# A change to a kernel

A Trainium2 kernel in raw Bass. Each change is traced through the code before it is run; then its result is given, and at the end why.

## The inputs

From the reference program:

~~~python
D_MODEL = 2048
BATCH = 1
SEQ = 256
DEPTH = 1
HEAD_DIM = 64
MIX_WIDTH = D_MODEL
SWA_WIDTH = 3 * MIX_WIDTH // 8
SWA_HEADS = SWA_WIDTH // HEAD_DIM
SWA_KV_HEADS = SWA_HEADS // 3
SWA_GROUP = SWA_HEADS // SWA_KV_HEADS
WINDOW = 128
SWA_BLOCK = 128
REL_BUCKETS = 32
REL_MAX_DIST = 128
GLA_WIDTH = 3 * MIX_WIDTH // 8
GLA_HEADS = 4
GLA_DV = GLA_WIDTH // GLA_HEADS
GLA_DK = GLA_DV // 2
GLA_LOWRANK = 16
GLA_CHUNK = 64
GATE_NORMALIZER = 16.0
GATE_LOG_MIN = -1.0
SB_WIDTH = MIX_WIDTH - SWA_WIDTH - GLA_WIDTH
SB_HEADS = SB_WIDTH // HEAD_DIM
SB_BLOCK = 128
D_FF = 4 * D_MODEL
RMS_EPS = 1e-6
NEG_INF = -1e30
PROJ_SIZES = (
    SWA_WIDTH, SWA_KV_HEADS * HEAD_DIM, SWA_KV_HEADS * HEAD_DIM,
    GLA_HEADS * GLA_DK, GLA_HEADS * GLA_DK, GLA_WIDTH, GLA_WIDTH, GLA_LOWRANK,
    SB_WIDTH, SB_WIDTH, SB_WIDTH,
)
PROJ_WIDTH = sum(PROJ_SIZES)
CTX_LEN = 256
GRID_W = 64
N_MIXERS = 3
MIXER_NA = 0
MIXER_GMLP = 1
MIXER_CONV = 2
NA_HEADS = 16
WIN_H = 8
WIN_W = 16
def setup_inputs(seed=0):
    out = dict(first_inputs(seed))
    for name, value in second_inputs(seed + 1).items():
        if name != "x":
            out[name + "_2"] = value
    return out
def setup_inputs(seed=0):
    import zlib
    import numpy as np
    out = dict(_drawn_inputs(seed))
    spreads = {}
    factors = {'swa_sinks': 4.052,
     'gla_gate_b': 4.154,
     'gla_norm': 3.685,
     'sb_out_norm': 2.789,
     'norm_mix_g_2': 8.0,
     'b_ada_2': 3.089,
     'na_q_g_2': 8.0,
     'na_k_g_2': 8.0,
     'na_rpb_2': 8.0,
     'ffn_conv_b_2': 27.274,
     'norm_ffn_g_2': 5.202}
    for name, (base, spread) in spreads.items():
        noise = np.random.default_rng([zlib.crc32(name.encode()), seed]).standard_normal(out[name].shape)
        drawn = base * np.exp(spread * noise) if base else spread * noise
        out[name] = __import__('jax').numpy.asarray(drawn.astype(out[name].dtype))
    for name, factor in factors.items():
        out[name] = (out[name] * factor).astype(out[name].dtype)
    return out
~~~

## The kernel

This version passes the check below. Parts that the changes do not touch are left out, as marked.

~~~python
import math
from contextlib import ExitStack, contextmanager
import numpy as np
import concourse.bass as bass
from concourse import mybir
F32 = mybir.dt.float32
F32R = mybir.dt.float32r
ACT = mybir.ActivationFunctionType
ALU = mybir.AluOpType
AXX = mybir.AxisListType.X
P = 128
S = 256
RT = S // P
D = 2048
KC = D // P
HD = 64
SWA_W = 768
DK, DV, LR, CH = 96, 192, 16, 64
SB_W = 512
NH, NHD = 16, 128
GRID, WIN_W = 64, 16
FFN = 5504
# ... lines 23 to 29 left out
PANELS_IN = [
# ... lines 31 to 35 left out
RING = 4
# ... lines 37 to 51 left out
NCONST = _at
def shape_constants():
# ... lines 54 to 65 left out
    first = np.clip(qc - WIN_W // 2, 0, GRID - WIN_W)
# ... lines 67 to 78 left out
C_ADAB, C_GATEB, C_CONV = 114, 210, 214
NCOLS = C_CONV + 4 * 2 * FC
# ... lines 81 to 84 left out
TURN_AT = [0, KC, 2 * KC, 3 * KC, 4 * KC, 6 * KC]
OT_AT = 5 * KC
FIRST_TERMS = {7: range(16, 19), 8: range(19, 23), 9: range(23, 27), 10: range(27, 30), 11: range(30, 32)}
class Steps:
    def __init__(self, eng, sem):
        self.eng, self.sem, self.n, self.turns = eng, sem, 0, []
    def mark(self, ins):
        ins.then_inc(self.sem, 1)
        self.n += 1
    def wait(self, back=0):
        value = self.n - back
        for var, per in self.turns:
            value = var * per + value
        self.eng.wait_ge(self.sem, value)
    def done(self, ins):
        self.mark(ins)
        self.wait()
# ... lines 102 to 105 left out
        at = self.n
# ... lines 107 to 112 left out
def program(nc, t, out):
    ctx = ExitStack()
    with ctx:
        def sb(name, shape, dt=F32):
            return ctx.enter_context(nc.sbuf_tensor(name, shape, dt))
        def sem(name):
            return ctx.enter_context(nc.semaphore(name))
# ... lines 120 to 124 left out
        both = act2.rearrange("p h k t -> p h (k t)")
# ... lines 126 to 131 left out
        cols = sb("cols", [P, NCOLS])
        mods = sb("mods", [P, 96])
# ... lines 134 to 144 left out
        with nc.sbuf_tensor("cst", [P, NCONST], F32) as cst, nc.sbuf_tensor("arena", [P, 17152], F32) as arena:
# ... lines 146 to 152 left out
        ps = ctx.enter_context(nc.psum_tensor("ps", [P, 8, 512], F32))
        G = [ps[:, 0:2, :], ps[:, 2:4, :]]
        Gf = [g.rearrange("p a b -> p (a b)") for g in G]
        X = [ps[:, 4 + b, :] for b in range(4)]
# ... lines 157 to 162 left out
        def area(first, *shape):
            n = int(np.prod(shape))
            v = arena[:, first:first + n]
            if len(shape) == 1:
                return v
            names = "abcd"[:len(shape)]
            return v.rearrange(f"p ({' '.join(names)}) -> p {' '.join(names)}",
                               **{names[i]: shape[i] for i in range(len(shape) - 1)})
        ident, ones = C("ident"), C("ones")
# ... lines 172 to 188 left out
        xs = area(0, RT, D)
# ... lines 190 to 196 left out
        nfin = area(11008, D)
        ctxr = area(13056, RT, D)
# ... lines 199 to 206 left out
        pT = area(8448, 2, 512)
        nsq = area(9472, 1024)
        nrs = area(10496, 1024)
# ... lines 210 to 217 stand in the diff
        cvt = area(6144, 1024)
        zz = [area(7168 + 1024 * q, 1024) for q in range(2)]
        negsink, sink = stat[:, 0:12], stat[:, 12:24]
        smax, snm, sden, ses = (stat[:, 24 + 24 * i:48 + 24 * i] for i in range(4))
        ssum, rstd = stat[:, 120:132], stat[:, 132:144]
        mss, mrs = stat[:, 144:156], stat[:, 156:168]
# ... lines 224 to 229 stand in the diff
        unit_used = sem("unit_used")
        drained = [sem("drained0"), sem("drained1")]
        act_step, dve_step, pool_step = sem("act_step"), sem("dve_step"), sem("pool_step")
# ... lines 233 to 238 left out
        a_f = sem("a_f")
        ss_a, rstd_ok, turned, a_hi, a_lo = (sem(n) for n in ("ss_a", "rstd_ok", "turned", "a_hi", "a_lo"))
# ... lines 241 to 243 left out
        w_s, w_t, w_nm, w_p, w_tr, w_pt, w_o, w_out_ok = (sem("swa_" + n) for n in
            ("scores", "logits", "max", "exp", "turned", "pt", "pv", "out"))
# ... lines 246 to 263 left out
        eh_ok = sem("eh_ok")
        n_eh, n_s, n_t, n_nm, n_p, n_pn, n_tr, n_pt, n_o, n_oc = (sem("na_" + n) for n in
# ... lines 266 to 272 stand in the diff
        D0_IN, D1_IN = 10, 6
        D_OUT = (D0_IN + 2, D1_IN + 2)
        D_MLP = (D_OUT[0] + 16, D_OUT[1] + 16)
        D_NA = (D_MLP[0], D_MLP[1] + 8)
        D_WO = (D_NA[0] + 2, D_NA[1] + 2)
        D_F1 = (D_WO[0] + 12, D_WO[1] + 12)
# ... lines 279 to 299 left out
        def _(sp):
            def load(u0, j, dst, src):
                if not (isinstance(u0, int) and u0 + j < RING):
                    sp.wait_ge(lo_done, u0 + (j - RING + 1))
                sp.dma_start(dst, src).then_inc(raw_full[j % RING], 16)
            def wide(u0, j, w, src, kk=2):
                dst = raw[:, j % RING, :].rearrange("p (k n) -> p k n", n=512)[:, 0:kk, 0:w]
                load(u0, j, dst, src)
            x_rows = t["x"].rearrange("b (r p) d -> p (b r) d", p=P)
            sp.dma_start(ident, t["consts"][:, 0:P]).then_inc(ident_in, 16)
# ... lines 310 to 313 left out
            for n, (name, c0, w) in enumerate(PANELS_IN):
                for j in range(8):
                    u = 8 * n + j
                    if name == "BV0":
                        if u >= RING:
                            sp.wait_ge(lo_done, u - RING + 1)
                        dst = raw[:, j % RING, :].rearrange("p (k n) -> p k n", n=512)
                        sp.dma_start(dst[:, :, 0:LR], w_in[:, 2 * j:2 * j + 2, 3584:3600]).then_inc(lr_ok[j % RING], 16)
# ... lines 322 to 327 left out
                    if u == 3:
                        sp.dma_start(cst[:, P:], t["consts"][:, P:]).then_inc(cst_in, 16)
# ... lines 330 to 360 left out
            with sp.Fori(1, 9) as i:
                for j in range(12):
                    first = (D, 0, 2 * D)[j // 4]
# ... lines 364 to 384 left out
            for j in range(16):
                c0 = 5120 + (j // 8) * FFN
# ... lines 387 to 396 left out
            for r in range(RT):
                sp.wait_ge(x_done, 4 + r)
                sp.dma_start(out_rows[:, r, 1536:D], x[:, r, 1536:D]).then_inc(stored, 16)
            sp.wait_ge(stored, 80)
        @block.gpsimd
        def _(pool):
# ... lines 403 to 406 left out
            pool.dma_start(sink, bass.AP(t["swa_sinks"].tensor, 0, [[0, P], [1, 12]])).then_inc(small_in, 16)
            pool.dma_start(gw[0:LR, :], t["gla_gate_w"][0]).then_inc(small_in, 16)
            own.wait()
# ... lines 410 to 433 left out
            pool.dma_start(bias_dram, bass.AP(bias_row.tensor, 0, [[0, P], [1, 12 * S]])).then_inc(ft_out, 16)
            pool.wait_ge(ft_out, 16)
            pool.wait_ge(turned, 8)
# ... lines 437 to 449 left out
            for n in (0, 3, 1, 2):
                pool.wait_ge(turned, 8 + (EARLY if n in (0, 3) else 8))
# ... lines 452 to 454 left out
            def ada_load(s, e, wait=True):
                if wait:
# ... lines 457 to 463 left out
            pool.dma_start(nfin, bass.AP(t["norm_final"].tensor, 0, [[0, P], [1, D]])).then_inc(nf_in, 16)
# ... lines 465 to 468 left out
            def turn(e, off):
                n = (3, 4, 5).index(e)
                pool.wait_ge(a_lo, TURN_AT[e] + 2)
                for at in range(1, 8):
                    pool.wait_ge(a_hi, TURN_AT[e] + 2 * at + 2)
                    pool.wait_ge(a_f, KC * n + 2 * at + 2)
                    k = slice(2 * at, 2 * at + 2)
                    pool.tensor_tensor(alo[:, k, off:off + S], turned_f[:, at % 2],
                                       ahi[:, k, off:off + S].bitcast(F32), ALU.subtract).then_inc(a_lo, 2)
            def turn_lo(e, at):
                s = 8 * (e - 3) + at
                pool.wait_ge(a_hi, TURN_AT[3] + 2 * s + 2)
                pool.wait_ge(a_f, 2 * s + 2)
                if e == 3:
                    for c in range(2):
                        pool.tensor_tensor(ctx_rows(1, 2 * at + c, 0, S), turned_c[:, at % 2, c],
                                           ctx_rows(0, 2 * at + c, 0, S).bitcast(F32), ALU.subtract).then_inc(a_lo, 1)
                else:
                    ks = slice(2 * at, 2 * at + 2)
                    pool.tensor_tensor(alo[:, ks, S:2 * S], turned_f[:, at % 2], ahi[:, ks, S:2 * S].bitcast(F32), ALU.subtract)\
                        .then_inc(a_lo, 2)
# ... lines 490 to 517 left out
            for c in range(14):
                pool.wait_ge(a_hi, OT_AT + c + 1)
                pool.tensor_tensor(alo[:, c, S:2 * S], oT[:, c, :], ahi[:, c, S:2 * S].bitcast(F32), ALU.subtract)\
                    .then_inc(a_lo, 1)
# ... lines 522 to 524 left out
        def _(act):
# ... lines 526 to 535 left out
            def split(u0, j, w=1024, extra=None):
# ... lines 537 to 545 left out
                act.activation(a, b, ACT.Copy).then_inc(hi_done, 1)
            def turn(e, off, gain, shift=None, order=range(8), at_=range(8)):
                for at in at_:
                    act.wait_ge(turned, 8 * e + at + 1)
                    for c in range(2):
# ... lines 551 to 553 left out
                        act.activation(ahi[:, k, off:off + S], z, ACT.Identity, scale=gain(k), bias=b).then_inc(a_hi, 1)
# ... lines 555 to 575 left out
            def evac_in(n):
# ... lines 577 to 585 left out
                elif name in ("BR0", "BR1", "BV0", "BV1"):
# ... lines 587 to 589 left out
                    c0 = 384 * int(name[2])
# ... lines 591 to 600 left out
            def swa(part, s):
# ... lines 602 to 611 left out
                elif part == "swa_b":
# ... lines 613 to 616 left out
                    act.activation(swp[:, s % 2, 0:k], X[2][:, 0:k], ACT.Copy).then_inc(w_pt, 1)
            def gla_a(n):
                if n == 0:
# ... lines 620 to 623 left out
                    own.wait()
# ... lines 625 to 635 left out
                if n == 1:
                    act.wait_ge(gla["turn"], 2)
                    for r in range(RT):
                        act.activation(kend[:, r, :], X[2 + r][:, 0:4 * DK], ACT.Copy).then_inc(gla["kend"], 1)
                if n in (2, 3):
# ... lines 641 to 643 left out
                    act.activation(m, ps[:, 4:6, 0:384], ACT.Copy).then_inc(gla["ic"], 1)
# ... lines 645 to 678 left out
            for m in range(8 * len(PANELS_IN)):
# ... lines 680 to 682 left out
                if n < len(PANELS_IN):
                    name, _, w = PANELS_IN[n]
# ... lines 685 to 725 left out
            def mlp_up(g):
                with own.loop(0, 2, 4) as i:
                    for j in range(4, 20):
# ... lines 729 to 734 left out
                        if j % 8 == 3:
# ... lines 736 to 739 left out
                            act.activation(ahi[:, bass.ds(i * 8 + 4 * q, 4), S:2 * S],
                                           sqr.rearrange("p (c t) -> p c t", t=S), ACT.Copy).then_inc(hid_a, 1)
# ... lines 742 to 756 left out
            act.activation(ctxr[:, 0, :], ctxr[:, 0, :], ACT.Copy, scale=rstd[:, 10:11]).then_inc(ctx_ok, 1)
            mlp_up(3)
            junk_a = X[2]
            def final_squares(n):
                cs = slice(512 * n, 512 * n + 512)
                act.wait_ge(drained[n % 2], D_MLP[n % 2] - 1 + n // 2)
# ... lines 763 to 767 left out
            def turn_step(e, at):
                act.wait_ge(turned, 8 * e + at + 1)
                if e == 3 and at == 0:
                    act.wait_ge(coef_ok, 2)
                for c in range(2):
                    k = 2 * at + c
                    z = (ps[:, 2 + at % 2, :] if e == 3 else X[at % 4])[:, c * S:c * S + S]
                    if e == 3:
                        act.activation(ctx_rows(0, k, 0, S), z, ACT.Identity, scale=coefs[:, 16 + k:17 + k],
                                       bias=modc[:, k:k + 1]).then_inc(a_hi, 1)
                    else:
                        act.activation(own_rows(0, k, 0, S), z, ACT.Identity, scale=coefs[:, k:k + 1],
                                       bias=mods[:, k:k + 1]).then_inc(a_hi, 1)
# ... lines 781 to 793 left out
            def scale_piece(c, dst, src, by):
                cs = slice(512 * c, 512 * c + 512)
                act.activation(dst[:, 0, cs], src[:, 0, cs], ACT.Copy, scale=by).then_inc(xs_a, 1)
# ... lines 797 to 808 left out
            own.done(act.activation(frms[:, 2, :], fsum[:, 0:2], ACT.Ln, scale=1.0 / D, bias=EPS))
# ... lines 810 to 812 left out
            act.activation(ones_r[:, :], ones, ACT.Copy)
# ... lines 814 to 819 left out
            def attend_a(i, m, lag=0):
                if not lag:
                    attend_exp(i, m)
                if 1 <= m - lag <= 4:
                    T = m - 1 - lag
                    a = i * 4 + (T - 4)
                    act.wait_ge(n_tr, a + (1 + AHEAD))
                    act.wait_ge(n_o, a + (AHEAD - 1))
# ... lines 828 to 833 stand in the diff
                act.wait_ge(n_norm, i * 3 + ((1 if r == 2 else 0) + AHEAD))
                act.activation(v, X[2], ACT.Ln, scale=1.0 / NHD, bias=EPS).then_inc(n_rs, 1)
                act.wait_ge(n_rs, i * 6 + (2 * r + 1 + AHEAD))
                act.activation(v, v, ACT.Exp, scale=-0.5).then_inc(n_rs, 1)
            def na_turn(i, first):
                u0 = i * 12 + U_NA
                for m in range(12):
                    if not (first and m == 0):
                        split(u0, m + 3)
                    if m == 0 and not first:
                        act.wait_ge(unit_used, u0)
                        act.activation(vv, Gf[1].rearrange("p (c t) -> p c t", t=S), ACT.Copy).then_inc(drained[1], 1)
                    if not first:
                        attend_a(i, m)
                    if m == 4:
                        act.wait_ge(unit_used, u0 + 4)
                        act.activation(nsq, Gf[0], ACT.Square)
                        act.activation(nsq_hi[:, :], Gf[0], ACT.Square).then_inc(n_sqa, 1)
# ... lines 852 to 859 stand in the diff
                    if m == 8:
                        act.wait_ge(unit_used, u0 + 8)
                        act.activation(nsq[:, 0:512], X[0], ACT.Square)
# ... lines 863 to 868 stand in the diff
            def heads_hi(chunks):
                for c in chunks:
                    act.wait_ge(n_oc, AHEAD + (NH - 2 if c < NH - 2 else NH))
                    act.activation(ahi[:, c, S:2 * S], oT[:, c, :], ACT.Copy).then_inc(a_hi, 1)
            act.wait_ge(unit_used, U_WO)
            heads_hi(range(4))
            act.activation(vv, Gf[1].rearrange("p (c t) -> p c t", t=S), ACT.Copy).then_inc(drained[1], 1)
# ... lines 876 to 881 left out
                    heads_hi((2 * m + 4, 2 * m + 5))
            heads_hi((14, 15))
# ... lines 884 to 889 stand in the diff
                    for r in range(RT):
                        own.done(act.activation(junk_w, x[:, r, 512 * n:512 * n + 512], ACT.Square,
                                                accum_out=psq[:, r, n:n + 1]))
# ... lines 893 to 900 stand in the diff
            act.sem_inc(psq2_ok, 1)
            act.wait_ge(mean_ok, 1)
            own.done(act.activation(frms[:, 1, :], frms[:, 0, :], ACT.Ln, scale=1.0 / D, bias=EPS))
# ... lines 904 to 906 left out
            g_ffn, b_ffn = (lambda k: coefs[:, 32 + k:33 + k]), (lambda k: mods[:, 48 + k:49 + k])
# ... lines 908 to 920 left out
            def conv_copy(pair, q, nc_, used):
                act.wait_ge(unit_used, used)
                act.activation(zz[q][:, 0:S * nc_].rearrange("p (c t) -> p c t", t=S), Z[q][:, 0:nc_, S:2 * S], ACT.Copy)                    .then_inc(z_half, 1)
            def conv_a(pair, q, nc_, summed):
                act.wait_ge(drained[q], summed)
                dst = (held, cvt)[q]
                act.wait_ge(f_h, pair * 3 + AHEAD)
                for c in range(nc_):
                    at = C_CONV + q * FC + c
                    ins = act.activation(dst[:, S * c:S * c + S], zz[q][:, S * c:S * c + S], ACT.Identity,
# ... lines 931 to 937 left out
            def hidden_hi(pair, n_local, nc_, down):
                act.wait_ge(unit_used, down)
                act.wait_ge(f_h, pair * 3 + (AHEAD + 1))
                act.activation(ahi[:, bass.ds(n_local * 4, nc_), S:2 * S],
                               cvt[:, 0:S * nc_].rearrange("p (c t) -> p c t", t=S), ACT.Copy).then_inc(f_h, 1)
# ... lines 943 to 952 left out
            with act.Fori(0, 2) as g:
                with act.Fori(0, 4) as n:
                    conv_pair(g * 4 + n, n, g * 96 + n * 16 + U_FFN, 4, [g * 6 + n + D_WO[q] for q in range(2)], g * 96 + U_FFN)
# ... lines 956 to 964 left out
        def _(dve):
# ... lines 966 to 970 left out
            def split(u0, j, w=1024):
# ... lines 972 to 974 left out
                if w < 1024:
                    a, b, c = (v.rearrange("p (k n) -> p k n", n=512)[:, 0:2, 0:w] for v in (a, b, c))
# ... lines 977 to 983 stand in the diff
                        k = 2 * order[at] + c
                        z = X[at % 4][:, c * S:c * S + S]
                        hi = f(ahi[:, k, off:off + S])
                        if shift:
                            dve.tensor_scalar(turned_f[:, at % 2, c, :], z, gain(k), shift(k), ALU.mult, ALU.add)\
                                .then_inc(a_f, 1)
                        else:
                            dve.scalar_tensor_tensor(out=alo[:, k, off:off + S], in0=z, scalar=gain(k), in1=hi,
                                                     op0=ALU.mult, op1=ALU.subtract).then_inc(a_lo, 1)
# ... lines 993 to 997 left out
            def rstd_diagonal():
                dve.wait_ge(rstd_ok, 1)
                for r in range(RT):
                    ins = dve.tensor_scalar(dg[:, P * r:P * r + P], ident, rstd[:, r:r + 1], None, ALU.mult)
                ins.then_inc(dg_ok, 1)
            dve.wait_ge(colT, 1)
            dve.tensor_copy(cols[:, 0:16], Gf[1][:, 0:16]).then_inc(cols_ok, 1)
            dve.wait_ge(cols_ok, 1)
            split(0, 0, 384)
            for at in range(8):
                turn(0, 0, lambda k: cols[:, k:k + 1], at_=(at,))
                for j in ((), (1, 2), (3,), (4,), (5,), (6,), (7,), ())[at]:
                    split(0, j, 384)
            def conditions():
                cc = cols[:, 64:96]
# ... lines 1013 to 1020 left out
            def evac_in(n):
                name = PANELS_IN[n][0]
                done, gf = drained[n % 2], Gf[n % 2]
# ... lines 1024 to 1035 left out
                nc_, dst = {"Q0": (3, sq_[:, 0:3, :]), "Q1": (3, sq_[:, 3:6, :]), "CQ": (4, cq), "CK": (4, ck)}[name]
                dve.tensor_tensor(dst, gf[:, 0:S * nc_].rearrange("p (c t) -> p c t", t=S),
                                  rb.unsqueeze(1).to_broadcast([P, nc_, S]), ALU.mult).then_inc(done, 1)
# ... lines 1039 to 1070 left out
            def gla_v(n):
                gd = gla
                if n in (0, 12):
# ... lines 1074 to 1080 left out
                    own.wait()
# ... lines 1082 to 1108 left out
                if n in (4, 5, 6):
                    c = n - 4
                    dve.wait_ge(gd["ds"], c + 1)
                    for h in range(4):
                        src = ps[0:DK, 6 + h // 2, DV * (h % 2):DV * (h % 2) + DV]
                        dst = state[0:DK, DV * h:DV * h + DV]
# ... lines 1115 to 1121 left out
                if n in (5, 6, 7):
# ... lines 1123 to 1127 left out
                    dve.tensor_tensor(m, m, ps[p0:p0 + CH, 4:6, 0:384], ALU.add).then_inc(gd["add"], 1)
# ... lines 1129 to 1145 left out
            def finish_v(part, n):
                a, b = ((0, SWA_W), (1536, D), (768, 1536))[n if part[:4] == "norm" else 2]
                if part == "norm_a":
# ... lines 1149 to 1166 left out
                    own.wait()
# ... lines 1168 to 1173 left out
                if part == "gate":
# ... lines 1175 to 1185 left out
                    own.wait()
# ... lines 1187 to 1192 left out
            for m in range(8 * len(PANELS_IN)):
                n, j = divmod(m + 3, 8)
                if m == 6:
                    dve.wait_ge(colT, 2)
                    dve.tensor_copy(cols[:, 16:C_CONV], Gf[1][:, 16:C_CONV]).then_inc(cols_ok, 1)
                    dve.tensor_copy(fT[0:12, :], Gf[1][0:12, S:2 * S]).then_inc(ft_ok, 1)
                    dve.tensor_copy(cols[:, C_CONV:NCOLS], Gf[1][:, 512:512 + NCOLS - C_CONV]).then_inc(cols_ok, 1)
# ... lines 1200 to 1229 left out
            def add_panel(n, q, used, done):
                dve.wait_ge(unit_used, used)
                v = x[:, :, 512 * n:512 * n + 512] if isinstance(n, int) else x[:, :, bass.ds(n * 512, 512)]
                dve.tensor_tensor(v, v, G[q], ALU.add).then_inc(done, 1)
# ... lines 1234 to 1265 left out
            def ada_slot(s, ks, cx):
                for k in ks:
# ... lines 1268 to 1271 left out
                    if k:
                        own.wait(1 if cx else 0)
                    own.mark(ada_term(s, k, piece, accL, 0, k == 0))
                    if cx:
                        if k:
                            own.wait(1)
                        own.mark(ada_term(s, k, piece, accC, 16, k == 0))
                    if k % 2 == 1:
                        own.wait()
# ... lines 1281 to 1315 left out
            def chunk_sums(dst, turned_, count, src, n, done):
                dve.wait_ge(turned_, count)
                dve.tensor_reduce(dst, src[:, 0:P * n].rearrange("p (c r) -> p c r", r=P), AXX, ALU.add).then_inc(done, 1)
            def final_product(n):
                cs = slice(512 * n, 512 * n + 512)
                if n == 2:
                    dve.wait_ge(a_lo, TURN_AT[4])
                dve.wait_ge(drained[n % 2], D_MLP[n % 2] - 1 + n // 2)
                dve.tensor_tensor(xs[:, :, cs], x[:, :, cs], nfin[:, cs].unsqueeze(1).to_broadcast([P, RT, 512]), ALU.mult)\
                    .then_inc(y_ok, 1)
            def turn_step(e, at):
                s = 8 * (e - 3) + at
                dve.wait_ge(a_hi, TURN_AT[3] + 2 * s + 2)
                if at >= 2:
                    dve.wait_ge(a_lo, TURN_AT[3] + 2 * s - 2)
# ... lines 1331 to 1363 left out
            own.done(dve.tensor_tensor_reduce(ps[:, 3, :], xs[:, 1, cs3], xs[:, 1, cs3], 1.0, 0.0, ALU.mult, ALU.add, fsq[:, 3, 3:4]))
            dve.wait_ge(fsq_ok, 1)
            own.done(dve.tensor_reduce(fsum[:, :], fsq[:, :, :], AXX, ALU.add))
            own.done(dve.tensor_scalar(frms[:, 0, :], fsum[:, 0:2], EPS / D, EPS * EPS, ALU.mult, ALU.add))
            dve.scalar_tensor_tensor(out=frms[:, 0, :], in0=fsum[:, 2:4], scalar=1.0 / D, in1=frms[:, 0, :],
                                     op0=ALU.mult, op1=ALU.add).then_inc(fvar_ok, 1)
            def scale_piece(c, dst, src, by):
                cs = slice(512 * c, 512 * c + 512)
                dve.tensor_scalar(dst[:, 1, cs], src[:, 1, cs], by, None, ALU.mult).then_inc(xs_v, 1)
# ... lines 1373 to 1390 left out
            def spread_early(m):
                if m in (1, 2):
# ... lines 1393 to 1405 stand in the diff
                    a = i * 4 + (m - 4)
                    hh, qb = m // 2, m % 2
# ... lines 1408 to 1413 left out
                    own.mark(dve.scalar_tensor_tensor(out=v[:, 0:S], in0=X[1][:, 0:S], scalar=NA_SCALE,
# ... lines 1415 to 1422 left out
                if m - lag in (3, 5):
                    hh = (m - lag - 3) // 2
                    dve.wait_ge(n_o, i * 4 + (m - lag - 5 + AHEAD))
                    dve.tensor_copy(oT[:, bass.ds(i * 2 + (hh - 2), 1), :], X[3][:, 0:S].unsqueeze(1)).then_inc(n_oc, 1)
            def norm(i, r):
                dve.wait_ge(n_rs, i * 6 + (2 * r + 2 + AHEAD))
                if r < 2:
                    dve.scalar_tensor_tensor(out=kT[:, r, :], in0=Gf[0][:, 512 * r:512 * r + 512], scalar=KG,
# ... lines 1431 to 1452 left out
            def na_turn(i, first):
                u0 = i * 12 + U_NA
                for m in range(12):
# ... lines 1456 to 1471 left out
                    if m == 10:
                        norm(i, 2)
                        if not first:
# ... lines 1475 to 1485 left out
            dve.wait_ge(a_lo, OT_AT + 14)
            dve.wait_ge(a_hi, OT_AT + 16)
            dve.tensor_tensor(alo[:, 14:16, S:2 * S], oT[:, 14:16, :], f(ahi[:, 14:16, S:2 * S]), ALU.subtract)\
                .then_inc(a_lo, 2)
            def ffn_gate(j):
                if 11 <= j < 19:
                    ada_terms(8, range(2 * j - 22, 2 * j - 20))
                if j == 21:
                    ada_out(8, 0)
                    dve.wait_ge(ada_col, ADA_N + 16)
# ... lines 1496 to 1506 stand in the diff
                gg = gate[:, bass.ds(n * 512, 512)].unsqueeze(1).to_broadcast([P, RT, 512])
                v = x[:, :, bass.ds(n * 512, 512)]
# ... lines 1509 to 1512 left out
            def add_last(q, used, done):
                dve.wait_ge(unit_used, used)
                tt = tmp.rearrange("p (r n) -> p r n", r=RT)
                cs = slice(1536, D)
                own.mark(dve.tensor_tensor(tt[:, 0, :], G[q][:, 0, :], gb[:, cs], ALU.mult))
                dve.tensor_tensor(tt[:, 1, :], G[q][:, 1, :], gb[:, cs], ALU.mult).then_inc(done, 1)
                own.wait()
# ... lines 1520 to 1525 stand in the diff
                    n = j // 8 - 1
# ... lines 1527 to 1537 stand in the diff
            dve.wait_ge(coef_ok, 3)
# ... lines 1539 to 1548 stand in the diff
            turn(5, 0, g_ffn, b_ffn, at_=(2,))
            scale_piece(3, xs, x, frms[:, 1, 1:2])
            turn(5, 0, g_ffn, b_ffn, at_=(3,))
            split(U_FFN, 3)
            for j in (4, 5):
                turn(5, 0, g_ffn, b_ffn, at_=(j,))
                split(U_FFN, j)
            turn(5, 0, g_ffn, b_ffn, at_=(6, 7))
            def add_halves():
                tt = tmp.rearrange("p (r n) -> p r n", r=RT)
                cs = slice(1536, D)
                for r in range(RT):
                    dve.wait_ge(*((half_rows, 1) if r == 0 else (unit_used, U_DOWN + 24)))
                    own.done(dve.tensor_tensor(tt[:, r, :], GD[1][:, r, :], gb2[:, cs], ALU.mult))
# ... lines 1563 to 1567 left out
            def conv_v(pair, q, nc_, summed):
                dst = (held, cvt)[q]
                dve.wait_ge(drained[q], summed)
                dve.wait_ge(f_a, pair * 3 + (1 + 2 * q))
                for tap in (0, 2):
                    for c in range(nc_):
                        z = zz[q][:, S * c:S * c + S]
                        v = dst[:, S * c:S * c + S]
                        w = cols[:, bass.ds(pair * 4 + (C_CONV + 2 * FC * (1 + tap) + q * FC + c), 1)]
# ... lines 1577 to 1586 left out
            def hidden_lo(pair, n_local, nc_):
                dve.wait_ge(f_h, pair * 3 + (AHEAD + 2))
                dst = (slice(None), bass.ds(n_local * 4, nc_), slice(S, 2 * S))
                rows_ = cvt[:, 0:S * nc_].rearrange("p (c t) -> p c t", t=S)
                dve.tensor_tensor(alo[dst], rows_, f(ahi[dst]), ALU.subtract).then_inc(f_h, 1)
# ... lines 1592 to 1614 left out
            for j in range(6, 24):
                split(U_DOWN, j)
                if j % 6 == 3:
                    n = j // 6 - 1
                    add_gated(n, n % 2, U_DOWN + 6 * n + 6, drained[n % 2], D_F1[n % 2] + 3 + n // 2 + 1, gb2, GD)
# ... lines 1620 to 1622 left out
        def _(pe):
# ... lines 1624 to 1678 left out
            def turn_rows(e, src, ready, order=range(8), at_=range(8)):
                for w in ready:
                    pe.wait_ge(*w)
                for at in at_:
                    if at >= 4 or e == 4:
                        pe.wait_ge(a_lo, TURN_AT[e] + 2 * (at - 4) + 2)
# ... lines 1685 to 1689 left out
                    ins.then_inc(turned, 1)
# ... lines 1691 to 1693 left out
            pe.transpose(Gf[1][:, 0:16], colrow[0:16, 0, :], ident[0:16, 0:16]).then_inc(colT, 1)
# ... lines 1695 to 1697 left out
            def other_columns():
# ... lines 1699 to 1709 left out
                pe.matmul(Gf[1][0:12, S:2 * S], relb[0:32, :], C("bucket")[0:32, :], start=True, stop=True).then_inc(colT, 1)
            def swa(part, s):
                n, c = divmod(s, 6)
                w = P if n == 0 else S
                if part == "swa_a":
                    if s == 0:
                        pe.wait_ge(drained[0], 6)
                        pe.wait_ge(drained[1], 1)
                        pe.wait_ge(a_lo, KC)
# ... lines 1719 to 1845 left out
            for m in range(8 * len(PANELS_IN)):
                n, j = divmod(m, 8)
                name, _, w = PANELS_IN[n]
# ... lines 1849 to 1854 left out
                if n == 0:
                    if j < 7:
                        first_steps(((0, 1, 2), (3, 4), (5,), (6,), (7,), (), ())[j])
                    pe.wait_ge(a_lo, 2 * j + 2)
# ... lines 1859 to 1886 left out
                if m == 13:
                    pe.wait_ge(dg_ok, 1)
                    pe.wait_ge(a_lo, KC)
                    pe.matmul(X[0][:, 0:S], ones, dg, start=True, stop=True).then_inc(rb_mm, 1)
# ... lines 1891 to 1895 left out
            for n in range(4):
                q = n % 2
                pe.wait_ge(drained[q], (D0_IN, D1_IN)[q] + n // 2)
                for j in range(8):
                    if n == 0 and j == RING:
                        finish_p("turn", 2)
                    if n == 0:
                        pe.wait_ge(a_lo, TURN_AT[1] + 2 * j + 2)
# ... lines 1904 to 1913 left out
            def ctx_step(at):
# ... lines 1915 to 1917 left out
                if at >= 2:
                    pe.wait_ge(a_lo, TURN_AT[3] + 2 * at - 2)
# ... lines 1920 to 1924 left out
                ins.then_inc(turned, 1)
            def mlp_turn(g, cx, first=False, last=False):
                for i in range(2):
                    for q in range(2):
# ... lines 1929 to 1933 left out
                        for j in range(8):
                            if i == 1 and q == 1 and j == 6:
                                ada_turn(accL, ADA_AT[0], [(ada_done, g * 16 + 8)], n=6)
                            if first and i == 0 and q == 0:
                                pe.wait_ge(a_lo, TURN_AT[2] + 2 * j + 2)
# ... lines 1939 to 1963 left out
            def own_steps(steps):
                for at in steps:
                    if at == 0:
                        pe.wait_ge(ada_col, ADA_N)
                    if at < 4:
                        pe.wait_ge(a_lo, TURN_AT[4])
                    else:
                        pe.wait_ge(a_lo, TURN_AT[4] + 2 * at - 6)
# ... lines 1972 to 1978 left out
                    ins.then_inc(turned, 1)
# ... lines 1980 to 1988 left out
            def first_keys():
                w = lambda m: (v[:, m % RING, :].rearrange("p (k n) -> p k n", n=256) for v in (whi, wlo))
                pe.wait_ge(drained[0], D_MLP[0])
                pe.wait_ge(a_lo, TURN_AT[4])
# ... lines 1993 to 1997 left out
                for m in range(4):
                    pe.wait_ge(a_lo, TURN_AT[4] + 4 * m + 4)
# ... lines 2000 to 2002 left out
            def attend_p(i, m, lag=0):
# ... lines 2004 to 2022 left out
                if 2 <= m - lag <= 5:
# ... lines 2024 to 2027 left out
                    if T == 0:
                        pe.wait_ge(drained[1], i + D_MLP[1])
# ... lines 2030 to 2045 left out
            def na_turn(i, first):
                u0 = i * 12 + U_NA
                if first:
                    first_keys()
                for m in range(4 if first else 0, 12):
# ... lines 2051 to 2053 left out
                    if m == 0:
                        pe.wait_ge(n_norm, i * 3 + (AHEAD - 1))
                    if m == 4:
# ... lines 2057 to 2064 stand in the diff
                        st, sp_ = k == 0, k == KC - 1
                        if part == 0 and sp_:
                            for c in range(2):
                                cs = slice(P * c, P * c + P)
                                for rows_, at in ((own_rows, 0), (ctx_rows, S)):
                                    for y, (a, b) in enumerate(terms(wh[:, kk, cs], wl[:, kk, cs], rows_(0, k, 0, S),
                                                                     rows_(1, k, 0, S), True)):
                                        ins = pe.matmul(G[0][:, c, at:at + S], a, b, start=False, stop=y == 2,
                                                        skip_group_check=True)
                        elif part == 0:
                            for c in range(2):
                                cs = slice(P * c, P * c + P)
                                for y, (a, b) in enumerate(terms(wh[:, kk, cs], wl[:, kk, cs], both[:, 0, 512 * k + S:512 * k + 3 * S],
                                                                 both[:, 1, 512 * k + S:512 * k + 3 * S], True)):
                                    ins = pe.matmul(G[0][:, c, :], a, b, start=st and y == 0, stop=False, skip_group_check=True)
                        elif part == 1:
                            for c in range(2):
                                cs = slice(P * c, P * c + P)
                                for y, (a, b) in enumerate(terms(wh[:, kk, cs], wl[:, kk, cs], own_rows(0, k, 0, S), own_rows(1, k, 0, S), True)):
                                    ins = pe.matmul(X[0][:, S * c:S * c + S], a, b, start=st and y == 0 and c == 0,
                                                    stop=sp_ and y == 2, skip_group_check=True)
                        else:
                            for r in range(4):
                                rows_ = ctx_rows if r >= 2 else own_rows
                                for y, (a, b) in enumerate(terms(wh[:, kk, :], wl[:, kk, :], rows_(0, k, P * (r % 2), P),
                                                                 rows_(1, k, P * (r % 2), P), False)):
# ... lines 2091 to 2103 stand in the diff
                        second_slot(i)
                    if m in (6, 7):
                        norm_sums(i, m - 6)
                    if m == 9 and not first:
# ... lines 2108 to 2115 left out
            for n in range(4):
                q = n % 2
                pe.wait_ge(drained[q], n // 2 + D_NA[q])
                for j in range(8):
                    if n == 0:
                        pe.wait_ge(a_lo, OT_AT + 2 * j + 2)
                    unit_rows(U_WO, 8 * n + j, q, 2 * j, S)
                    if n == 0 and j < 6:
# ... lines 2124 to 2133 stand in the diff
            def pair_units(u0, nc_, count, first=False):
                for q in range(2):
                    pe.wait_ge(drained[q], count(q))
                    for j in range(8):
                        if first and q == 0:
# ... lines 2139 to 2145 stand in the diff
                    pair_units(U_FFN, 4, lambda q: D_WO[q], True)
                with pe.Fori(1 if first else 0, 4) as n:
                    pair_units(g * 96 + n * 16 + U_FFN, 4, lambda q: g * 6 + n + D_WO[q])
                with pe.Fori(0, 2) as n:
                    for q in range(2):
                        pe.wait_ge(drained[q], g * 6 + n + (D_WO[q] + 4))
# ... lines 2152 to 2190 left out
~~~

## The check

Each version is built for the chip and then run in the instruction-level simulator with its race detector on. The run must end, and the outputs must be finite and agree with the reference within bounds. A version can fail by a data race, a semaphore race, a deadlock, NaN or inf, wrong values, a read of memory that it has not written, or a refusal by the build. The simulator fills memory that was never written with NaN and refuses most reads of bytes that still belong to an earlier tile.

## Change 1, to the kernel above

~~~diff
--- before.py
+++ after.py
@@ -210,8 +210,7 @@
         ada2 = area(11520, 2, 4, TAIL_W)
         acc2 = area(14592, TAIL_W)
         gb = area(14976, D)
-        gdiag = area(4096, D)
-        gdiag2, gb2 = area(9472, D), area(11520, D)
+        gb2 = area(11520, D)
         turned_f, turned_c = area(8448, 2, 2, S), area(3072, 2, 2, S)
         tmp = area(4096, 1024)
         held = area(5120, 1024)
@@ -224,6 +223,7 @@
         bias_row = nc.dram_tensor("swa_bias_row", [12, S], F32, kind="Internal").ap()
         bias_dram = nc.dram_tensor("swa_bias_scratch", [P, 12 * S], F32, kind="Internal").ap()
         tab_dram = nc.dram_tensor("na_table_scratch", [112, P], F32, kind="Internal").ap()
+        gate_dram = nc.dram_tensor("gate_rows", [2, D], F32, kind="Internal").ap()
         eb_dram = nc.dram_tensor("na_bias_scratch", [P, 16 * 384], F32, kind="Internal").ap()
         raw_full = [sem(f"raw_full{i}") for i in range(RING)]
         hi_done, lo_done = sem("hi_done"), sem("lo_done")
@@ -266,7 +266,7 @@
             ("bias", "scores", "logits", "max", "exp", "probs", "turned", "pt", "pv", "out"))
         n_sq, n_nsum, n_rs, n_norm = (sem("na_" + n) for n in ("sq", "nsum", "rs", "norm"))
         n_sqa = sem("na_squares")
-        gb_mm, gb_ok, gb_rd = sem("gb_mm"), sem("gb_ok"), sem("gb_rd")
+        gb_ok, gate_out, gate_in = sem("gb_ok"), sem("gate_out"), [sem(f"gate_in{i}") for i in range(2)]
         x_done, stored, half_rows = sem("x_done"), sem("stored"), sem("half_rows")
         z_half, mlp_half_ok = sem("z_half"), sem("mlp_half_ok")
         f_a, f_v, f_h = sem("f_a"), sem("f_v"), sem("f_h")
@@ -828,6 +828,14 @@
                     act.activation(pT[:, T % 2, :], X[2], ACT.Copy).then_inc(n_pt, 1)
                 if lag:
                     attend_exp(i, m)
+            def gate_column(n):
+                act.wait_ge(gb_ok, n + 1)
+                c0 = (32, 80)[n]
+                act.dma_start(gate_dram[n].rearrange("(c p) -> p c", p=P), mods[:, c0:c0 + KC],
+                              allow_slow_non_contiguous=True).then_inc(gate_out, 16)
+            def gate_row(n, dst):
+                act.wait_ge(gate_out, 16 * n + 16)
+                act.dma_start(dst, bass.AP(gate_dram.tensor, n * D, [[0, P], [1, D]])).then_inc(gate_in[n], 16)
             def inv_rms(i, r):
                 v = nrs[:, 512 * (r % 2):512 * (r % 2) + 512]
                 act.wait_ge(n_nsum, i * 3 + (r + 1))
@@ -852,8 +860,7 @@
                     if m == 6:
                         if first:
                             act.wait_ge(x2_ok, 1)
-                            act.wait_ge(gb_mm, 1)
-                            act.activation(gb[:, 1024:D], Gf[1], ACT.Copy).then_inc(gb_rd, 1)
+                            gate_column(0)
                         inv_rms(i, 0)
                     if m == 7:
                         inv_rms(i, 1)
@@ -863,6 +870,8 @@
                         act.activation(nsq_hi[:, 0:512], X[0], ACT.Square).then_inc(n_sqa, 1)
                     if m == 10:
                         inv_rms(i, 2)
+                    if m == 11 and first:
+                        gate_row(0, gb)
             na_turn(0, True)
             with act.Fori(1, 8) as i:
                 na_turn(i, False)
@@ -884,6 +893,10 @@
             junk_w = area(7424, 512)
             for j in range(10, 35):
                 split(U_WO, j)
+                if j == 23:
+                    gate_column(1)
+                if j == 28:
+                    gate_row(1, gb2)
                 if j % 8 == 1 and j > 9:
                     n = j // 8 - 2
                     act.wait_ge(x4_ok, n + 1)
@@ -893,8 +906,6 @@
             act.wait_ge(x4_ok, 3)
             for r in range(RT):
                 own.done(act.activation(junk_w, x[:, r, 1024:1536], ACT.Square, accum_out=psq[:, r, 2:3]))
-            act.wait_ge(gb_mm, 2)
-            act.activation(gb2[:, 0:512], ps[:, 0, :], ACT.Copy).then_inc(gb_rd, 1)
             for r in range(RT):
                 act.wait_ge(x4_ok, 4 + r)
                 own.done(act.activation(junk_w, x[:, r, 1536:D], ACT.Square, accum_out=psq[:, r, 3:4]))
@@ -977,7 +988,10 @@
                 dve.tensor_tensor(a, b, c, ALU.subtract).then_inc(lo_done, 1)
             def turn(e, off, gain, shift=None, order=range(8), at_=range(8)):
                 for at in at_:
-                    dve.wait_ge(a_hi, TURN_AT[e] + 2 * at + 2)
+                    if shift:
+                        dve.wait_ge(turned, 8 * e + at + 1)
+                    else:
+                        dve.wait_ge(a_hi, TURN_AT[e] + 2 * at + 2)
                     if shift and (at >= 2 or e == 4):
                         dve.wait_ge(a_lo, TURN_AT[e] + 2 * at - 2)
                     for c in range(2):
@@ -1393,13 +1407,8 @@
                     residual_row(m - 1)
                 if m == 3:
                     dve.wait_ge(ada_col, ADA_N)
-                    own.done(dve.tensor_tensor(mods[:, 32:48], mods[:, 32:48], cols[:, C_ADAB + 32:C_ADAB + 48], ALU.add))
-                    dve.tensor_tensor(gdiag.rearrange("p (c n) -> p c n", n=P), ident.unsqueeze(1).to_broadcast([P, KC, P]),
-                                      mods[:, 32:48].unsqueeze(2).to_broadcast([P, KC, P]), ALU.mult).then_inc(gb_ok, 1)
-                if m == 6:
-                    dve.wait_ge(gb_mm, 1)
-                    for b in range(2):
-                        dve.tensor_copy(gb[:, 512 * b:512 * b + 512], X[1 + 2 * b]).then_inc(gb_rd, 1)
+                    dve.tensor_tensor(mods[:, 32:48], mods[:, 32:48], cols[:, C_ADAB + 32:C_ADAB + 48], ALU.add)\
+                        .then_inc(gb_ok, 1)
             KG, QG = cols[:, R_KG:R_KG + 1], cols[:, R_QG:R_QG + 1]
             def attend_v(i, m, lag=0):
                 if m < 4:
@@ -1496,11 +1505,6 @@
                     own.done(dve.tensor_tensor(mods[:, 48:96], mods[:, 48:96], cols[:, C_ADAB + 48:C_ADAB + 96], ALU.add))
                     dve.scalar_tensor_tensor(out=coefs[:, 32:48], in0=mods[:, 64:80], scalar=1.0, in1=cols[:, 48:64],
                                              op0=ALU.add, op1=ALU.mult).then_inc(coef_ok, 1)
-                if 22 <= j < 26:
-                    b = j - 22
-                    for c in range(4 * b, 4 * b + 4):
-                        own.mark(dve.tensor_scalar(gdiag2[:, P * c:P * c + P], ident, mods[:, 80 + c:81 + c], None, ALU.mult))
-                    own.wait()
                     dve.sem_inc(gb_ok, 1)
             def add_gated(n, q, used, done, count, gate, acc=G):
                 dve.wait_ge(unit_used, used)
@@ -1520,6 +1524,7 @@
                 dve.tensor_tensor(x[:, 0, cs], x[:, 0, cs], tt[:, 0, :], ALU.add).then_inc(x4_ok, 1)
                 dve.wait_ge(done, D_WO[q])
                 dve.tensor_tensor(x[:, 1, cs], x[:, 1, cs], tt[:, 1, :], ALU.add).then_inc(x4_ok, 1)
+            dve.wait_ge(gate_in[0], 16)
             for j in range(10, 35):
                 split(U_WO, j)
                 if j % 8 == 3:
@@ -1527,11 +1532,7 @@
                     add_gated(n, n % 2, U_WO + 8 * n + 8, drained[n % 2], D_NA[n % 2] + n // 2 + 1, gb)
                     dve.sem_inc(x4_ok, 1)
                 ffn_gate(j)
-            def gate_copy(b):
-                dve.wait_ge(gb_mm, b + 2)
-                dve.tensor_copy(gb2[:, 512 * b:512 * b + 512], ps[:, b, :]).then_inc(gb_rd, 1)
             add_last(1, U_WO + 32, drained[1])
-            gate_copy(1)
             dve.wait_ge(psq2_ok, 1)
             dve.tensor_reduce(frms[:, 0, :], psq[:, :, :], AXX, ALU.add).then_inc(mean_ok, 1)
             dve.wait_ge(rms_ok, 1)
@@ -1539,10 +1540,9 @@
             g_ffn, b_ffn = (lambda k: coefs[:, 32 + k:33 + k]), (lambda k: mods[:, 48 + k:49 + k])
             scale_piece(0, xs, x, frms[:, 1, 1:2])
             scale_piece(1, xs, x, frms[:, 1, 1:2])
-            gate_copy(2)
-            gate_copy(3)
             turn(5, 0, g_ffn, b_ffn, at_=(0,))
             dve.wait_ge(a_f, 2 * KC + 2)
+            dve.wait_ge(a_hi, TURN_AT[5] + 2)
             dve.tensor_tensor(alo[:, 0:2, 0:S], turned_f[:, 0], f(ahi[:, 0:2, 0:S]), ALU.subtract).then_inc(a_lo, 2)
             turn(5, 0, g_ffn, b_ffn, at_=(1,))
             scale_piece(2, xs, x, frms[:, 1, 1:2])
@@ -2057,8 +2057,6 @@
                         pe.wait_ge(n_norm, i * 3 + AHEAD)
                     if m == 8:
                         pe.wait_ge(drained[1], i + D_MLP[1])
-                        if first:
-                            pe.wait_ge(gb_rd, 3)
                     pe.wait_ge(lo_done, u0 + (m + 1))
                     for kk in range(4):
                         k = 4 * j + kk
@@ -2091,13 +2089,6 @@
                                     ins = pe.matmul(Gf[1][:, S * r:S * r + S], a, b, start=st and y == 0 and r % 2 == 0,
                                                     stop=sp_ and y == 2, skip_group_check=True)
                     ins.then_inc(unit_used, 1)
-                    if first and m == 5:
-                        pe.wait_ge(gb_ok, 1)
-                        pe.wait_ge(a_lo, OT_AT)
-                        pe.wait_ge(drained[1], D_MLP[1])
-                        for b, bank in enumerate((X[1], X[3], G[1][:, 0, :], G[1][:, 1, :])):
-                            ins = pe.matmul(bank, ones, gdiag[:, 512 * b:512 * b + 512], start=True, stop=True)
-                        ins.then_inc(gb_mm, 1)
                     if not first:
                         attend_p(i, m)
                     if m == 0:
@@ -2124,10 +2115,9 @@
                         attend_p(8, j + 1, 1)
                     if 8 * n + j == 17:
                         ada_turn(acc3, X[1], [(ada_done, 128)])
-            for b in range(4):
-                pe.wait_ge(drained[b // 2], D_WO[b // 2])
-                pe.wait_ge(gb_ok, b + 2)
-                pe.matmul(ps[:, b, :], ones, gdiag2[:, 512 * b:512 * b + 512], start=True, stop=True).then_inc(gb_mm, 1)
+            pe.wait_ge(drained[0], D_WO[0])
+            for _ in range(7):
+                pe.matmul(ps[:, 0, 0:320], ones, cst[:, 0:320], start=True, stop=True)
             def ffn_steps(steps):
                 for at in steps:
                     turn_rows(5, xs, [(xs_a, 4 + at // 2 + 1), (xs_v, 4 + at // 2 + 1)], at_=(at,))
@@ -2139,7 +2129,7 @@
                             if j in (0, 1, 2, 3):
                                 ffn_steps(((0, 1, 2, 3), (4,), (5,), (6, 7))[j])
                             pe.wait_ge(a_lo, TURN_AT[5] + 2 * j + 2)
-                            pe.wait_ge(gb_rd, 7)
+                            pe.wait_ge(drained[1], D_WO[1])
                         unit_merged(u0, 8 * q + j, q, nc_, 2 * j)
             def ffn_group(g, first):
                 if first:
~~~

### Trace

1. Hunks in order.
- Areas: `gdiag` and `gdiag2` go; `gb2` stays at arena 11520..13568 and `gb` at 14976..17024.
- New DRAM scratch `gate_dram` [2, 2048].
- Semaphores: `gb_mm` and `gb_rd` go; `gate_out` and the pair `gate_in` come.
- Scalar queue: new `gate_column(n)` (mods to DRAM) and `gate_row(n, dst)` (DRAM to all 128 partitions). They are called at m == 6 and m == 11 of the first `na_turn`, and at j == 23 and j == 28 of the U_WO loop. The Scalar copies into `gb` and `gb2` go.
- Vector `turn`: with `shift` it waits on `turned`, not `a_hi`.
- Vector m == 3: the add on mods 32:48 now increments `gb_ok`; the diagonal and copies go.
- `ffn_gate`: the 22..25 block goes, and its `sem_inc(gb_ok, 1)` falls under `if j == 21`.
- Vector: `wait_ge(gate_in[0], 16)` before the U_WO loop; `gate_copy` goes; an `a_hi` wait comes before the subtraction for at = 0.
- Tensor: the `gb_rd` waits and ones × diagonal products go; seven filler matmuls into bank 0 come; `drained[1]` replaces `gb_rd` in `pair_units`.

2. Does `gb_ok` still count right? The first increment rides on the add of mods 32:48. The second is `dve.sem_inc(gb_ok, 1)` at j == 21, after `own.done(...)` on mods 48:96, which waits for that add. `gate_column(0)` waits 1 and reads 32:48. `gate_column(1)` waits 2 and reads 80:96, inside 48:96. Both sources are complete before the DMA is issued.

3. Does `gate_out` mix two DMAs? The Trainium skill's DMA page warns that two DMAs in flight on one semaphore can fill each other's count. Here `gate_row(0, gb)` waits 16 at m == 11, before `gate_column(1)` is issued; `gate_row(1, gb2)` waits 32. Only one is in flight at a time, so DRAM row n is complete before it is read back.
The shapes match: `(c p) -> p c` with p = 128 is [128, 16], against mods [128, 16]. Row n starts at n·2048 and broadcasts 2048 elements by a zero step on the source. All sides are SBUF or DRAM, legal for the Scalar queue.

4. Is `gb` free at m == 11? It overlaps `ctxr` (13056..17152). Scalar itself waits `turned` for each step of e == 3 in `turn_step`, so the transposes that read `ctxr` have finished. `acc2` ends at or before the start of `gb` if TAIL_W is 384 (its line is left out; the earlier code already placed `gb` there). The readers of `gb` are `add_gated` and `add_last` on Vector, after `dve.wait_ge(gate_in[0], 16)`. Row 0 is ordered.

5. Is `gb2` free at j == 28? It overlaps `ada2` (11520 up). `gb_ok` = 2 comes after `dve.wait_ge(ada_col, ADA_N + 16)`, and Tensor's last turn waits `(ada_done, 128)`. The adaptive terms are finished before the write. The write side shows no fault.

6. Who waits for `gb2` to arrive? The increment is `.then_inc(gate_in[n], 16)` with n = 1. `gate_in` is a name that this change introduces, so every wait on it must be an added line. The added lines hold one Vector wait, on `gate_in[0]`. None names `gate_in[1]`.
The readers are `add_halves`, `tensor_tensor(tt[:, r, :], GD[1][:, r, :], gb2[:, cs], ALU.mult)`, and `add_gated(n, ..., gb2, GD)` for n = 0, 1, 2 in the U_DOWN loop. Their waits are on `half_rows`, `unit_used` and `drained`.

7. Could another chain carry that completion? Before, Vector did three of the copies itself after `gb_mm`, Scalar did the first with `gb_rd`, and Tensor waited `gb_rd` 7 before the first merged unit. Now `pair_units` waits `drained[1]` at D_WO[1], which `add_last` meets from U_WO data. Scalar issues the DMA and goes on; its later increments (`rms_ok`, `a_hi`, `hi_done`) show only that the DMA was issued. The DMA page says the ordering available is the completion semaphore. No engine ever waits for row 1, so the DMA write of arena 11520..13568 and Vector's reads are unordered, however much time the FFN loop leaves between them.

8. The `turn` hunk. For e = 5, `turn(5, 0, g_ffn, b_ffn, ...)` on Vector waits `turned` ≥ 40 + at + 1 and reads `z = X[at % 4]`, bank 4 + at % 4. Scalar's `turn` waits the same `turned` value and reads its z (the line is left out; Vector's is the bank the transpose filled). For at = 0 both wait for 41, then both may read bank 4, all partitions.
The PSUM page states that a ScalarE read against a VectorE read of one bank × quadrant also collides. Before, `a_hi` put Vector behind Scalar; now nothing does. This is a second unordered meeting, if the check counts two reads as a conflict.

9. Does the data order of that turn hold otherwise? At at = 0 the subtraction waits `a_hi` TURN_AT[5] + 2 before reading `ahi`. For at ≥ 1 Pool waits both `a_hi` and `a_f`, and Tensor's reuse of X waits `a_lo`, which follows both. `turned_f` reuse at at ≥ 2 still waits `a_lo`. Values are right.

10. The filler: `pe.wait_ge(drained[0], D_WO[0])` holds bank 0 until Vector has read panel n = 2 out of it. Seven writes of 320 fp32 fit one bank. The two loads `consts[:, 0:P]` and `[:, P:]` fill cst. The next group in bank 0 is in `pair_units`, behind the same `drained[0]` count; its start flag is in left-out lines. Nothing printed reads the filler.

11. Can the new waits hang? Scalar at j == 23 needs Vector's j == 21, which needs splits through 21 and Tensor's unit 17; Scalar has issued those halves by then. At m == 6 it needs Vector's m == 3 and `ada_col`. Neither chain leads back to the waiting Scalar step.

12. Weighing: values and counts work out, and no cycle appears. The missing wait on `gate_in[1]` leaves DMA write against Vector read of `gb2` unordered on every schedule. The shared X bank read of step 8 comes earlier in the program and falls in the same class, though it depends on read-read being counted. The forecast is a data race.

Verdict before the run: it fails with a data race (chance of passing: 4 in 100).

### Result

The version failed with a data race.

~~~text
PsumBankConflict: PSUM bank conflict (core 0): Activation READ(ps) and the earlier DVE READ(ps) both use PSUM bank 4, partitions 0-31, and nothing orders them: the earlier instruction is DVE instruction #1689 and engine Activation is only synchronized with DVE instructions through #1686.
Prior Instruction I-6700 : DVE TensorScalarPtr out=[dt.float32@arena_set+8704:[[17152, 128], [1, 256]]] in=[dt.float32@ps_set+2304:[[4096, 128], [1, 256]], dt.float32@coefs_set+33:[[48, 128], [1, 1]], dt.float32@mods_set+49:[[96, 128], [1, 1]]] op0=AluOpType.mult reverse0=False op1=AluOpType.add reverse1=False apply_transpose=False is_tensor_scalar_addr=False is_scalar_tensor_tensor=False is_tensor_tensor_scan=False negate_second_output=False  update:S[a_f]++1
Current Instruction I-3620 : ACT Activation wait:S[turned]>=41 out=[dt.float32r@act2_set:[[16384, 128], [1, 256]]] in=[dt.float32@ps_set+2048:[[4096, 128], [1, 256]], dt.float32@mods_set+48:[[96, 128], [1, 1]], dt.float32@coefs_set+32:[[48, 128], [1, 1]], 0] func=ActivationFunctionType.Identity  update:S[a_hi]++1
~~~

## Trying a fix

Step 8 found this fault: I-6700, Vector's `turn` for at = 0, c = 1, and Scalar's I-3620, behind `turned` 41, share bank 4 unordered. Restoring the `a_hi` wait orders them. Step 6 gives the second slip, mended too: no engine waits for `gate_in[1]`.

~~~diff
--- before.py
+++ after.py
@@ -989,8 +989,5 @@
             def turn(e, off, gain, shift=None, order=range(8), at_=range(8)):
                 for at in at_:
-                    if shift:
-                        dve.wait_ge(turned, 8 * e + at + 1)
-                    else:
-                        dve.wait_ge(a_hi, TURN_AT[e] + 2 * at + 2)
+                    dve.wait_ge(a_hi, TURN_AT[e] + 2 * at + 2)
                     if shift and (at >= 2 or e == 4):
                         dve.wait_ge(a_lo, TURN_AT[e] + 2 * at - 2)
@@ -1613,4 +1610,5 @@
                 conv_pair(n + 8, n, n * 16 + U_LAST, 4, [n + D_F1[q] for q in range(2)])
             conv_pair(10, 2, U_LAST + 32, 3, [2 + D_F1[q] for q in range(2)])
+            dve.wait_ge(gate_in[1], 16)
             for j in range(6, 24):
                 split(U_DOWN, j)
~~~

Vector again reads each X bank only after both Scalar activations on it, and row 1 has landed before the first `add_gated` that reads `gb2`. `add_halves` likely follows that loop. Scalar issues row 1 at j == 28 of U_WO without needing Vector's later loop, so no cycle arises. The remaining risk is a conflict in left-out lines, such as the filler's read of `cst[:, 0:320]` or another use of the `gb2` area. A pass is likely. Chance of passing: 85 in 100.

The patched version failed with a data race.

~~~text
RaceCondition: Single-core race (core 0)
READ(arena) without proper synchronization with prior op WRITE(arena) that updates gate_in1 to 16, but this READ only waited on gate_in1 >= 0. The prior op is SDMA packets on HWDGE queue of Activation (qActDynamicHW) engines 0,1,2,3,4,5,6,7,8,9,10,11,12,13,14,15 (#9 on engine 0).
Prior Instruction I-3575 : ACT DMACopy wait:S[gate_out]>=32 out=[dt.float32@arena_set+11520:[[17152, 128], [1, 2048]]] in=[dt.float32@gate_rows_set+2048:[[0, 128], [1, 2048]]] queue=qActDynamicHW mode=Copy oob_is_err=True cce_op=AluOpType.bypass single_packet=False ant_dge_precooked=True  update:S[gate_in1]+=16
Current Instruction I-7042 : DVE TensorTensor out=[dt.float32@arena_set+4096:[[17152, 128], [1, 1024]]] in=[dt.float32@ps_set:[[4096, 128], [1, 1024]], dt.float32@arena_set:R[DVE_tmp_7051][[17152, 128], [0, 2], [1, 512]]] op=AluOpType.mult  update:S[drained0]++1
~~~

### A second try, on top of the first

The first try's bank 4 fault is gone; its wait on `gate_in[1]` fell short. I-3575 is the Scalar queue's DMA of `gate_row(1, gb2)`, behind `gate_out` 32, writing arena 11520 with 2048 elements. I-7042 is Vector's product into `tmp` (4096) of banks 0 and 1 with 512 arena columns at a register offset, counted on `drained0`. That is the first product of `add_gated` with a loop variable as n, likely called with `gb2` from a `Fori` in the left-out lines before the U_DOWN loop. It had waited for `gate_in1` >= 0 only, because the wait stood at that later loop. The wait has to precede every reader of `gb2`. The straight-line place before `add_halves` is defined comes after the last Vector `turn` and before the FFN loops, and covers them all, so the later wait moves there.

~~~diff
--- before.py
+++ after.py
@@ -1552,4 +1552,5 @@
                 split(U_FFN, j)
             turn(5, 0, g_ffn, b_ffn, at_=(6, 7))
+            dve.wait_ge(gate_in[1], 16)
             def add_halves():
                 tt = tmp.rearrange("p (r n) -> p r n", r=RT)
@@ -1610,5 +1611,4 @@
                 conv_pair(n + 8, n, n * 16 + U_LAST, 4, [n + D_F1[q] for q in range(2)])
             conv_pair(10, 2, U_LAST + 32, 3, [2 + D_F1[q] for q in range(2)])
-            dve.wait_ge(gate_in[1], 16)
             for j in range(6, 24):
                 split(U_DOWN, j)
~~~

Vector now meets the full 16 of `gate_in[1]` once, before the FFN loops, so every later read of `gb2` follows the DMA in Vector's own order. Scalar issued that DMA at j == 28 of U_WO and needs only Vector's j == 21 for it, so no deadlock follows. What remains is a hidden conflict in left-out FFN lines, though the detector has already reached the first such read; a pass is likely. Chance of passing: 90 in 100.

The patched version passed the check.

The run confirms that both faults are gone in the simulator; the patched version was not run on a chip. The restored `a_hi` wait and the `gate_in[1]` wait together cure them, and neither was tested alone. Given up is the overlap of Vector's and Scalar's reads of one X bank in `turn`. The added `dve.wait_ge(a_hi, TURN_AT[5] + 2)` is now redundant. The `Fori` and the `gb2` argument named in the second try are inferred, since their lines are left out. The second try named only Vector's j == 21 as what Scalar's DMA needs. The DMA also stands behind Scalar's split of unit 28 of U_WO, and the load of that unit waits on `lo_done` for Vector's splits through j == 24. Those too come before the new wait, so no cycle arises.

## Why change 1 failed

The Trainium skill's PSUM page decides the first fault: two engines may not use one bank × quadrant at once, reads against reads included. Before the change, Vector's wait on `a_hi` held its read until Scalar had finished both halves.

The second fault falls under the rule of the DMA page: data has landed only once the full completion increment has been waited for. Before the change no DMA wrote `gb2`: Vector made three of the four copies itself, and Tensor's wait for `gb_rd` 7 stood before the merged units.

A chip would be exposed to harm. The PSUM page reports Scalar-read with Vector-read on one bank raising `PSUM_COLLISION`, with readers mostly getting wrong data, when the streams overlap; this kernel on a chip is not run.

The trace in hindsight. The forecast was right. Step 8 holds the reported cause, with the right wait value 41 and bank 4, but step 12 leaned on the `gate_in[1]` fault and left step 8 conditional: "it depends on read-read being counted". The message settles that it is counted.

Step 8 inferred Scalar's z bank from Vector's because the line is left out; the address 2048 in the message confirms it. Step 4 rested on TAIL_W and step 10 on a start flag, both in left-out lines.

The second fault, steps 6 and 7, is real: with the bank conflict gone, the first try's run failed on it. Step 6 listed as readers of `gb2` only `add_halves` and the U_DOWN loop. The run showed an earlier one, at a register offset, so the first try's wait came too late and its forecast of the first reader was wrong. The patched version waits before all of them.

To carry over. When a change swaps a wait on another engine's result for a wait on the shared producer, check whether both engines can then read one PSUM bank in the same 32-partition quadrant at once, since two reads conflict as well. For each semaphore that a new DMA increments, find the wait in front of the first reader, and where lines are left out, place it ahead of every loop that could hold one.
